# A change to a kernel

A Trainium2 kernel in raw Bass. Each change is traced through the code before it is run; then its result is given, and at the end why.

## The inputs

From the reference program:

~~~python
D_MODEL = 1024
BATCH = 1
SEQ = 1024
DEPTH = 1
CHUNK = 64
HEAD_DIM = 64
N_BRANCH = 4
BRANCH_WIDTH = D_MODEL // N_BRANCH
CONV_WIDTH = 3
SC_WIDTH = BRANCH_WIDTH
SB_HEADS = BRANCH_WIDTH // HEAD_DIM
SB_WIDTH = SB_HEADS * HEAD_DIM
SB_BLOCK = 128
RW_HEADS = BRANCH_WIDTH // HEAD_DIM
RW_WIDTH = RW_HEADS * HEAD_DIM
RW_DECAY_LORA = 64
RW_A_LORA = 64
RW_GATE_LORA = 128
RW_GN_EPS = 64e-5
RW_DECAY_SCALE = math.exp(-0.5)
SG_GROUPS = 4
SG_WIDTH = BRANCH_WIDTH
SG_GROUP_WIDTH = SG_WIDTH // SG_GROUPS
SG_CHUNK = 128
D_FF = ((8 * D_MODEL // 3 + 127) // 128) * 128
RMS_EPS = 1e-6
LN_EPS = 1e-5
SC_OFF = 0
SB_OFF = SC_OFF + 3 * SC_WIDTH
RW_OFF = SB_OFF + 3 * SB_WIDTH
RW_COLS = 3 * RW_WIDTH + RW_DECAY_LORA + RW_A_LORA + RW_GATE_LORA
SG_OFF = RW_OFF + RW_COLS
GATE_OFF = SG_OFF + 2 * SG_WIDTH
IN_COLS = GATE_OFF + N_BRANCH * D_MODEL
D_MIX = D_MODEL
A_HEAD_DIM = 64
A_HEADS = (D_MIX // 2) // A_HEAD_DIM
A_WIDTH = A_HEADS * A_HEAD_DIM
BLOCK = 128
B_HEADS = 8
def setup_inputs(seed=0):
    out = dict(first_inputs(seed))
    for name, value in second_inputs(seed + 1).items():
        if name != "x":
            out[name + "_2"] = value
    return out
def setup_inputs(seed=0):
    import zlib
    import numpy as np
    out = dict(_drawn_inputs(seed))
    spreads = {}
    factors = {'gate_b': 3.707,
     'rw_w2': 4.082,
     'rw_a0': 7.69,
     'rw_k_k': 8.0,
     'rw_k_a': 6.841,
     'rw_gn_g': 7.526,
     'rw_gn_b': 8.0,
     'sg_ln_g': 8.0,
     'sg_ln_b': 8.0,
     'sg_b': 6.434,
     'ffn_norm_g': 2.807,
     'rel_bias_2': 8.0,
     'norm_gain_2': 6.438,
     'a_q_gain_2': 8.0,
     'a_k_gain_2': 8.0,
     'q_c_gain_2': 8.0,
     'kv_c_gain_2': 8.0,
     'qn_gain_2': 8.0,
     'qr_gain_2': 8.0,
     'kn_gain_2': 8.0,
     'kr_gain_2': 8.0}
    for name, (base, spread) in spreads.items():
        noise = np.random.default_rng([zlib.crc32(name.encode()), seed]).standard_normal(out[name].shape)
        drawn = base * np.exp(spread * noise) if base else spread * noise
        out[name] = jnp.asarray(drawn.astype(out[name].dtype))
    for name, factor in factors.items():
        out[name] = (out[name] * factor).astype(out[name].dtype)
    return out
~~~

## The kernel

This version passes the check below. Parts that the changes do not touch are left out, as marked.

~~~python
import itertools
import math
from contextlib import ExitStack
import numpy as np
import concourse.bass as bass
from concourse import mybir
P = 128
T = 1024
D = 1024
KT = D // P
HALF = 512
NB = T // P
# ... lines 13 to 34 left out
FR = mybir.dt.float32r
# ... lines 36 to 39 left out
for _name, _count in (("mix_g", 8), ("gate_b", 32), ("sc_w", 6), ("mu", 8), ("w0", 2), ("a0", 2),
                      ("k_k", 2), ("k_a", 2), ("r_k", 2), ("gn_g", 2), ("gn_b", 2), ("ffn_g", 8), ("fin_g", 8), ("g2", 8),
# ... lines 42 to 52 left out
T_FFN = 72
T_IN2 = T_FFN + FT
T_UKV = T_IN2 + 24
# ... lines 56 to 62 left out
P_WO = P_BR + 32
P_FFN = P_WO + 8
P_IN2 = P_FFN + 8 * 6
# ... lines 66 to 77 left out
def outs_through(t):
# ... lines 79 to 82 left out
    if t < T_FFN:
        return P_WO + (t - T_WO + 1)
    if t < T_IN2:
        c, b = down_block(t)
        return P_FFN + 8 * c + (2 if c < 5 else 4) * (b + 1)
# ... lines 88 to 92 left out
def down_block(t):
    n = t - T_FFN
    return (n // 4, n % 4) if n < 20 else (5, n - 20)
QUADS = ("B11", "T1", "T2", "T3", "B21", "T4", "B22")
# ... lines 97 to 111 left out
MERGE_ORDER = [(0, 0), (0, 1), (1, 0), (1, 1), (0, 2), (1, 2), (0, 3), (1, 3)] + \
    [(d, n) for d in range(2, KT) for n in range(4)]
def merge_adds(q):
    return sum(n > 0 for _, n in MERGE_ORDER[:q + 1])
PRM_DMAS = 15 + 6 + 2
PAR_DMAS = 2 + 6
SEMS = (
    "w_split", "prm_clear", "prm_in", "rel_in", "par_in", "h_ready", "x_out", "gate_ready",
    "y_split", "p_ready", "bias_rows", "bias_out", "at_s", "q_split", "kv_split", "pos_in",
    "at_pt_copied0", "at_pt_copied1", "out_taken", "consts", "wsg_copied", "wsg_ready", "masks", "rk_m", "rk_p", "rk_lv",
    "merge_add", "quads", "causal", "square", "square_used", "col_t", "cols", "x_t",
    "v_turned", "v_taken", "sg_normed", "sg_mixed", "sg_done", "sb_z", "sb_pt_copied",
    "sb_cut", "sb_pt", "sb_y_free", "sb_y", "sb_run",
    "rk_z", "rk_th", "rk_lora", "rk_sig", "rk_kk1", "rk_square", "rk_ss", "rk_max", "rk_rinv", "rk_cum",
    "rk_exp", "rk_bonus", "rk_bonus_p", "rk_vb", "rk_prep", "rk_xg", "rk_mats", "rk_mats_taken",
    "rk_m_p", "rk_x", "rk_x_added", "rk_tok_t", "rk_tok0", "rk_tok1", "rk_diag", "rk_post", "rk_post0",
    "rk_post1", "rk_chain", "rk_local", "rk_state", "rk_y", "rk_y_sb", "rk_yc", "rk_yc_sb", "rk_yc_sq", "rk_var",
    "rk_var_ln", "rk_rstd", "rk_g", "rk_y_done",
    "g_split", "h_split", "bias_p", "n2_sq", "n2_ss", "n2_q", "at_z", "at_o_taken", "at_o",
    "at_p", "at_pt", "at_root", "at_half_gated", "rot", "sines",
    "hn_sq", "hn_ss", "rot_used", "rope_mid", "hn_rt", "mix_high", "c_high", "tiles",
    "out_t", "w_high", "root", "high", "x_turned", "tok_root", "x_scaled", "sc_done", "sg_var", "sg_root",
    "sb_e", "sb_p", "c_first", "silu", "g_raw", "g_high", "angles", "x_normed", "p_free0", "p_free1",
    "x_acc", "scaled", "m_split", "conv_mid", "n2_rt", "mix_split", "w_loaded0", "w_loaded1", "x_in0", "x_in1",
    "gate_stored0", "gate_stored1", "gate_in0", "gate_in1", "gate_in2", "gate_in3", "x_back0",
    "x_back1", "table_in0", "table_in1", "table_in2", "stored0", "stored1", "pool_own", "act_own", "dve_own",
)
SECOND_USE = {
    "xs_high": ("rk_m_p", 20), "xs_raw": ("rk_x", 20), "xs_sum": ("rk_x_added", 20), "x_split": ("rk_tok_t", 8),
    "up_sum": ("rk_mats", 10), "up_high": ("rk_mats_taken", 10), "up_low": ("rk_lv", 10), "up_p": ("rk_p", 20),
    "up_t1": ("rk_kk1", 2), "up_q": ("rk_ss", 2), "up_u3": ("rk_max", 2), "up_c22": ("rk_rinv", 2),
    "up_c21": ("rk_cum", 2), "up_c12": ("rk_exp", 6), "up_free": ("rk_vb", 2), "g_stored0": ("rk_bonus", 2),
# ... lines 144 to 150 stand in the diff
                  sg_ln_b, sg_w, sg_b, sg_out, w_o, ffn_norm_g, w_up, ffn_conv_w, w_down,
                  final_norm_g, positions_2, rel_bias_2, norm_gain_2, w_in_2, a_q_gain_2,
                  a_k_gain_2, q_c_gain_2, w_uq_2, kv_c_gain_2, w_ukv_2, qn_gain_2, qr_gain_2,
                  kn_gain_2, kr_gain_2, w_out_2, bucket_table, rope_freq, out):
    x_spill = nc.dram_tensor("x_spill", [P, KT, T], F32, kind="Internal").ap()
    gates_spill = nc.dram_tensor("gates_spill", [32, P, T], F32, kind="Internal").ap()
    g_spill = nc.dram_tensor("g_spill", [FT, P, T], F32, kind="Internal").ap()
    bias_spill = nc.dram_tensor("bias_spill", [HEADS_A, 1152], F32, kind="Internal").ap()
    with ExitStack() as ctx:
        base = [-(-nc.sbuf_base // 32) * 32]
        def at(name, shape, dtype, offset):
            return nc.alloc_sbuf_tensor_at(name, shape, dtype, offset=offset)
        def fixed(name, shape, dtype=F32):
            size = int(np.prod(shape[1:])) * 4
            h = at(name, shape, dtype, base[0])
            base[0] += -(-size // 32) * 32
            return h
        ident = fixed("ident", [P, P])
        ones = fixed("ones", [P, P])
        head_ones = fixed("head_ones", [P, P])
        cos_t = at("cos_t", [P, T], F32, base[0])
        sum_2 = cos_t
        masks = fixed("masks", [P, NB * 2, C])
        rope_turn = at("rope_turn", [P, P], F32, base[0])
        group_sel = fixed("group_sel", [4, 2, P])
        col = fixed("col", [P, NCOL])
        k_a_rest = fixed("k_a_rest", [P, 2])
        a_q_scaled = fixed("a_q_scaled", [P, 1])
        q_scaled = fixed("q_scaled", [P, 2])
        sin_t = at("sin_t", [P, T], F32, base[0])
        up_scale = sin_t
        fin_scale = sin_t
# ... lines 183 to 270 left out
        m_hi = at("m_hi", [P, KT, T], FR, X0)
        m_lo = at("m_lo", [P, KT, T], FR, A0 + 32 * K)
        x_back = at("x_back", [P, 2, T], F32, H0 + 56 * K)
        x_mid = at("x_mid", [P, KT, T], F32, A0)
        first_place = {"B11": H0, "T1": H0 + 16 * K}
        rest = [X0 + 4 * K * n for n in range(8)] + [A0 + 32 * K + 4 * K * n for n in range(7)]
        def quad_place(quad, j):
            if quad in first_place:
                return first_place[quad] + 4 * K * j
            n = QUADS.index(quad) - 2
            return rest[3 * n + j - 1] if j else H0 + 32 * K + 4 * K * n
        x_quad = {(quad, j): (at(f"x_hi_{quad}_{j}", [P, HALF], FR, quad_place(quad, j)),
                              at(f"x_lo_{quad}_{j}", [P, HALF], FR, quad_place(quad, j) + 2 * K))
                  for quad in QUADS for j in range(4)}
# ... lines 285 to 344 left out
        past = {name: first for name, (_, first) in SECOND_USE.items()}
# ... lines 346 to 350 left out
        def pcol(name, n=0):
            c = ROWS[name] + n
            return col[:, c:c + 1]
        def raw_block(slot, k, a=0, b=None):
            n = 1024 // k
            return w_raw[:, slot, 0:k * n].rearrange("p (k c) -> p k c", k=k)[:, :, a:b]
        def weight_dmas(t):
# ... lines 358 to 367 left out
            if t < T_FFN:
# ... lines 369 to 413 left out
        def slot(p):
            if P_FFN <= p < P_IN2 and p % 4 >= 2:
                return sm[:, 2 * (p % 2):2 * (p % 2) + 2, :].rearrange("p a b -> p (a b)")
            if P_BR <= p < P_BR + EARLY:
                return sm[:, 2:4, :].rearrange("p a b -> p (a b)")
            return gp[:, p % 2, :]
# ... lines 420 to 429 left out
        def w_slot(n):
# ... lines 431 to 433 left out
            c = slice(HALF * (r % 2), HALF * (r % 2) + HALF)
# ... lines 435 to 442 left out
        def slot_frees(p):
            return frees_before(p - 2 if P_FFN + 2 <= p < P_IN2 else p)
# ... lines 445 to 483 left out
        def _(sp):
            wait = Waits(sp, None)
            def load_weights(t):
                if t >= 2:
                    sp.wait_ge(s["w_split"], t - 1)
# ... lines 489 to 495 left out
            rows = [("gate_b", gate_b[0]), ("sc_w", sc_conv_w[0]),
                    ("mu", rw_mu[0]), ("w0", rw_w0[0]), ("a0", rw_a0[0]), ("k_k", rw_k_k[0]),
                    ("k_a", rw_k_a[0]), ("r_k", rw_r_k[0]), ("gn_g", rw_gn_g[0]), ("gn_b", rw_gn_b[0]), ("ffn_g", ffn_norm_g[0]),
# ... lines 499 to 531 left out
            for t in range(2, T_GATE + 2):
                load_weights(t)
                if t == 4:
                    wait("bias_rows")
                    sp.dma_start(bias_spill, bias_vec[:, :]).then_inc(s["bias_out"], 16)
# ... lines 537 to 572 left out
            def spill_mid(d):
                p = P_WO + d
                sp.wait_ge(s[f"p_free{p % 2}"], frees_before(p) + 1)
                sp.dma_start(x_spill[:, d, :], x_mid[:, d, :]).then_inc(s[f"mid_out{d % 4}"], 16)
            sp.wait_ge(s["p_ready"], P_WO)
            for d in range(KT):
# ... lines 579 to 583 left out
                else:
                    sp.wait_ge(s["w_split"], T_FFN - 1 + d - (KT - 2))
# ... lines 586 to 595 left out
            def load_mid(d):
                sp.dma_start(x_mid[:, d, :], x_spill[:, d, :]).then_inc(s[f"mid_in{d // 2}"], 16)
            for p in range(FT):
# ... lines 599 to 602 left out
                elif p == FT - 2:
                    sp.wait_ge(s["up_low"], past["up_low"] + 7 * (FT - 1))
                    load_weights(T_FFN)
                    load_weights(T_FFN + 1)
# ... lines 607 to 626 left out
            for c in range(6):
                for b in range(4 if c < 5 else 2):
                    load_weights(T_FFN + 2 + 4 * c + b)
                    if 4 * c + 4 + b < FT:
                        load_g(4 * c + 4 + b)
            for t in range(T_IN2 + 2, T_UKV):
                load_weights(t)
                if t == T_IN2 + 12:
                    sp.wait_ge(s["x_normed"], KT)
                    sp.dma_start(x_spill, x_mid[:, :, :]).then_inc(s["x_out"], 16)
# ... lines 637 to 642 left out
            sp.wait_ge(s["bias_out"], 16)
            sp.wait_ge(s["w_split"], T_UKV)
            load_table(0, table_0)
            sp.wait_ge(s["p_ready"], P_LATENT)
# ... lines 647 to 677 left out
        def _(pool):
# ... lines 679 to 695 left out
            def split_weights(t):
                pool.wait_ge(s[f"w_loaded{t % 2}"], loaded_value(t))
                if T_FFN <= t < T_FFN + 2:
                    pool.wait_ge(s["up_p"], past["up_p"] + 7 * FT - (1 - t % 2) * 2)
                elif t >= 2:
                    pool.wait_ge(s["p_ready"], outs_through(t - 2))
# ... lines 702 to 707 left out
                pool.tensor_tensor(w_lo[:, t % 2, 0:n], w_raw[:, t % 2, 0:n], w_hi[:, t % 2, 0:n].bitcast(F32),
                                   ALU.subtract).then_inc(s["w_split"], 1)
# ... lines 710 to 861 left out
            for t in range(T_FFN, T_IN2 + 1):
# ... lines 863 to 876 left out
            pool.wait_ge(s["w_split"], T_UQ + 1)
# ... lines 878 to 880 left out
            k_roped(1, slice(32, C))
# ... lines 882 to 888 left out
            pool.wait_ge(s["w_split"], T_UQ + 2)
            pool.wait_ge(s["tiles"], 5)
            pool.wait_ge(s["n2_q"], 11 + 4)
            k_roped(0, slice(C, C + 32))
# ... lines 893 to 914 left out
        def _(pe):
            wait = Waits(pe, None)
            def product(p, weights, rows, hi, lo, k0=0, split=None, low=None, halves=(0, 1), both=False):
                n = len(weights)
                for half in halves:
                    c = slice(HALF * half, HALF * half + HALF)
                    o = slot(p)[0:rows, c]
                    for k, (wh, wl) in enumerate(weights):
                        if split and (half == 0 or both):
                            wait(split)
                        pe.matmul(o, wh, hi[:, k0 + k, c], start=(k == 0), stop=False)
                        pe.matmul(o, wh, lo[:, low[k] if low else k0 + k, c], start=False, stop=False)
                        mm = pe.matmul(o, wl, hi[:, k0 + k, c], start=False, stop=(k == n - 1))
                return mm
            def ring(t, a, b):
                return w_hi[:, t % 2, a:b], w_lo[:, t % 2, a:b]
            def whole(t, p, hi, lo, split=None, both=False):
                pe.wait_ge(s["w_split"], t + 1)
                if p >= 2:
                    pe.wait_ge(s[f"p_free{p % 2}"], slot_frees(p))
                product(p, [ring(t, P * k, P * k + P) for k in range(8)], P, hi, lo, split=split, both=both) \
                    .then_inc(s["p_ready"], 1)
            def follow(t, p, hi, lo, signal, late=0):
                pe.wait_ge(s["w_split"], t + 1)
                pe.wait_ge(s[f"p_free{p % 2}"], slot_frees(p) - late)
                for k in range(KT):
                    wait(signal)
                    wh, wl = ring(t, P * k, P * k + P)
                    for half in range(2):
                        c = slice(HALF * half, HALF * half + HALF)
                        o = slot(p)[:, c]
                        pe.matmul(o, wh, hi[:, k, c], start=(k == 0), stop=False)
                        pe.matmul(o, wh, lo[:, k, c], start=False, stop=False)
                        mm = pe.matmul(o, wl, hi[:, k, c], start=False, stop=(k == KT - 1))
                mm.then_inc(s["p_ready"], 1)
            def x_sums(e):
                pe.wait_ge(s["x_acc"], 6 * e + 6)
                pe.wait_ge(s["square"], KT * (e + 1))
                for half in range(2):
                    c = slice(HALF * half, HALF * half + HALF)
# ... lines 955 to 1013 left out
            def sg_mix(b):
# ... lines 1015 to 1019 left out
                for n in range(4):
                    tt = 4 * half + n
                    c = slice(P * n, P * n + P)
# ... lines 1023 to 1075 left out
            for g in range(32):
                pe.wait_ge(s["w_split"], T_GATE + g + 1)
                if g >= 2:
                    pe.wait_ge(s["gate_ready"], g - 1)
                for half in range(2):
                    mm = product(T_GATE + g, [ring(T_GATE + g, P * k, P * k + P) for k in range(8)], P, h_hi, h_lo,
                                 halves=(half,))
                    if half:
                        mm.then_inc(s["p_ready"], 1)
# ... lines 1085 to 1091 left out
            def rk_lora(ft):
                for half in range(2):
                    c = slice(HALF * half, HALF * half + HALF)
# ... lines 1095 to 1131 left out
            def part(q):
                return slice(C * q, C * q + C)
            def rk_products(ft, o, lhs, rhs):
                for u in range(NB):
                    for q in range(2):
                        for hh in range(2):
                            c = slice(P * u + C * q, P * u + C * q + C)
# ... lines 1139 to 1205 left out
            def rk_rounds(ft, beside):
                pe.wait_ge(s["rk_mats_taken"], 5 * ft + 3)
                for n in range(1, 6):
# ... lines 1209 to 1219 left out
                    for hh in range(2):
# ... lines 1221 to 1223 left out
                        for u in range(NB):
                            c = slice(C * u, C * u + C)
# ... lines 1226 to 1235 left out
            def merge(d, n, halves=(0, 1)):
                t, q = T_BR + d, MERGE_ORDER.index((d, n))
                p = P_BR + q
                if halves[0] == 0:
                    pe.wait_ge(s["w_split"], t + 1)
# ... lines 1241 to 1243 left out
                for half in halves:
                    c = slice(HALF * half, HALF * half + HALF)
                    o = slot(p)[:, c]
                    for k in range(2):
                        if d == 0 and half == 0:
                            wait("y_split")
                        wh, wl = ring(t, 256 * n + P * k, 256 * n + P * k + P)
                        hi, lo = y_hi[2 * n + k], y_lo[2 * n + k]
                        pe.matmul(o, wh, hi[:, c], start=(k == 0), stop=False)
                        pe.matmul(o, wh, lo[:, c], start=False, stop=False)
                        mm = pe.matmul(o, wl, hi[:, c], start=False, stop=(k == 1))
                if halves[-1] == 1:
                    mm.then_inc(s["p_ready"], 1)
# ... lines 1257 to 1307 left out
                if ch < NCH - 1:
                    for ft in range(2):
                        for hh in range(2):
                            mm = pe.matmul(state_place(ch)[part(hh), ft, :],
                                           s_step[ft][part(hh), q, u, :], s_all[part(hh), ch, ft, :],
                                           start=False, stop=True, skip_group_check=True)
                    mm.then_inc(s["rk_chain"], 1)
                for ft in range(2):
                    for hh in range(2):
                        mm = pe.matmul(gp[part(hh), ft, HALF * q + C * u:HALF * q + C * u + C], s_all[part(hh), ch, ft, :],
                                       zr[part(hh), ft, C * ch:C * ch + C], start=False, stop=True,
                                       skip_group_check=True)
                if ch < NCH - 1:
                    rk_local(ch + 1)
            mm.then_inc(s["rk_y"], 1)
            for ft in range(2):
                pe.wait_ge(s["rk_y_sb"], ft + 1)
                if ft == 1:
                    p = P_BR + EARLY - 1
                    pe.wait_ge(s[f"p_free{p % 2}"], frees_before(p) + 1)
                head_sum(y_sb[ft], 2 * ft, "rk_yc", center)
            for ft in range(2):
                if ft == 0:
                    merge(0, 1)
                pe.wait_ge(s["rk_yc_sb"], ft + 1)
                head_sum(yc_sq[ft], 2 * ft, "rk_var")
            merge(1, 0)
            for ft in range(2):
                pe.wait_ge(s["rk_var_ln"], ft + 1)
                pe.wait_ge(s["rk_xg"], 1)
                head_sum(zr[:, 7, :], 2 * ft, "rk_g", lora[:, 1, P * ft:P * ft + P])
# ... lines 1339 to 1351 stand in the diff
                elif p == 1 and i == 2:
                    pe.wait_ge(s["root"], 1)
                elif p >= 2 and i in (0, 2):
                    pe.wait_ge(s["up_free"], past["up_free"] + (2 * (p - 2) + (2 if i == 0 else 1)))
                if i == 4:
                    pe.wait_ge(s["up_t1"], past["up_t1"] + p + 1)
                elif i == 5:
                    pe.wait_ge(s["up_u3"], past["up_u3"] + p + 1)
                elif i == 6:
                    pe.wait_ge(s["up_c22"], past["up_c22"] + p + 1)
                o = up_bank(p, i)
                hi, lo = w_slot(n)
                for j in range(4):
                    xh, xl = x_quad[QUADS[i], j]
                    wh, wl = hi[:, P * j:P * j + P], lo[:, P * j:P * j + P]
                    pe.matmul(o, wh, xh[:, :], start=(i < 4 and j == 0), stop=False, skip_group_check=True)
                    pe.matmul(o, wh, xl[:, :], start=False, stop=False, skip_group_check=True)
                    mm = pe.matmul(o, wl, xh[:, :], start=False, stop=(j == 3), skip_group_check=True)
                mm.then_inc(s["up_p"], 1)
            for p in range(FT):
                for i in range(7):
                    up_product(p, i)
                    if p == 0 and i == 3:
                        x_sums(0)
            for c in range(6):
                for d in range(KT):
                    p = P_FFN + 8 * c + d
                    n = down_tiles(c)
                    t = T_FFN + (4 * c + d // 2 if c < 5 else 20 + d // 4)
                    pe.wait_ge(s["w_split"], t + 1)
                    if p < P_FFN + 4:
                        pe.wait_ge(s["up_free"], past["up_free"] + (2 * FT - (2 if d < 2 else 0)))
                    pe.wait_ge(s[f"p_free{p % 2}"], slot_frees(p))
                    for k in range(n):
# ... lines 1386 to 1388 left out
                        wh, wl = ring(t, a, a + P)
                        hi, lo = g_tile[c % 2][k]
                        for half in range(2):
                            cols = slice(HALF * half, HALF * half + HALF)
                            o = slot(p)[:, cols]
                            pe.matmul(o, wh, hi[:, cols], start=(k == 0), stop=False)
                            pe.matmul(o, wh, lo[:, cols], start=False, stop=False)
                            mm = pe.matmul(o, wl, hi[:, cols], start=False, stop=(k == n - 1))
                    mm.then_inc(s["p_ready"], 1)
            def turn_rope(view, place):
                for half in range(2):
                    c = slice(HALF * half, HALF * half + HALF)
# ... lines 1401 to 1490 left out
            def scores_a(j, hh, qb, o, a, m):
                rows = slice(C * hh, C * hh + C)
# ... lines 1493 to 1496 left out
            pe.wait_ge(s["w_split"], T_UKV + 1)
            def latent(n):
                kind, j = LATENT[n]
                p = P_LATENT + n
                if kind == "r":
                    pe.wait_ge(s["w_split"], T_UQ + 1)
                    pe.wait_ge(s["q_split"], 2)
                elif kind == "q" and j:
                    pe.wait_ge(s["w_split"], T_UQ + 2)
                pe.wait_ge(s[f"p_free{p % 2}"], frees_before(p))
                if kind == "t":
                    pe.wait_ge(s["n2_q"], 11 + 5 + j)
                    for half in range(2):
                        c = slice(HALF * half, HALF * half + HALF)
                        mm = pe.matmul(gp[:, p % 2, c], rope_turn[:, :], q_rope[:, j, c], start=True, stop=True)
                elif kind == "k":
                    mm = product(p, [ring(T_UKV, P * j, P * j + P)], P, ckv_hi, ckv_lo)
                elif kind == "v":
                    wh, wl = ring(T_UKV, HALF, 2 * HALF)
                    for half in range(2):
                        o, c = gp[:, p % 2, HALF * half:HALF * half + HALF], slice(P * (2 * j + half), P * (2 * j + half) + P)
                        pe.matmul(o, ckv_hi[:, 0, c], wh, start=True, stop=False)
                        pe.matmul(o, ckv_lo[:, 0, c], wh, start=False, stop=False)
                        mm = pe.matmul(o, ckv_hi[:, 0, c], wl, start=False, stop=True)
                else:
                    t, c = (T_UQ, P * j) if kind == "r" else (T_UQ, 256) if j == 0 else (T_UQ + 1, P * (j - 1))
                    mm = product(p, [ring(t, 384 * k + c, 384 * k + c + P) for k in range(2)], P, cq_hi, cq_lo)
                mm.then_inc(s["p_ready"], 1)
# ... lines 1525 to 1544 left out
            def scores_b(j, hh, qb, o, a, m):
                rows = slice(0, P if hh else DQK)
# ... lines 1547 to 1561 left out
            for d in range(KT):
                t, p = T_OUT + d, P_OUT + d
                pe.wait_ge(s["w_split"], t + 1)
                pe.wait_ge(s[f"p_free{p % 2}"], frees_before(p))
                product(p, [ring(t, P * k, P * k + P) for k in MIX_ORDER], P, mix_hi, mix_lo,
                        split="mix_split" if d == 0 else None, low=MIX_ORDER).then_inc(s["p_ready"], 1)
# ... lines 1568 to 1571 left out
        def _(act):
# ... lines 1573 to 1575 left out
            def x_high(k, gain):
                act.activation(h_hi[:, k, :], x_mid[:, k, :], ACT.Copy, scale=gain).then_inc(s["high"], 1)
            def x_squared(e, k):
                ring = 2 if e == 0 else 4
                if k >= ring:
                    act.wait_ge(s["x_acc"], 6 * e + max(1, k - ring))
                act.activation(x_square(e, k), x_mid[:, k, :], ACT.Square,
# ... lines 1583 to 1598 left out
            for i in range(16):
                half, k = divmod(i, KT)
                wait("h_ready")
                act.activation(h_hi[:, k, HALF * half:HALF * half + HALF], sm[:, i % 4, :], ACT.Copy,
                               scale=pcol("mix_g", k)).then_inc(s["high"], 1)
            for t in range(T_GATE):
# ... lines 1605 to 1607 left out
                act.wait_ge(s["p_ready"], t + 1)
# ... lines 1609 to 1615 left out
                elif n < 4:
                    act.wait_ge(s["bias_out"], 16)
# ... lines 1618 to 1628 left out
            def gate(g):
                act.wait_ge(s["p_ready"], T_GATE + g + 1)
                if g >= 2:
                    act.wait_ge(s[f"gate_stored{g % 2}"], 16 * (g // 2))
                act.activation(gate_out[:, g % 2, :], gp[:, g % 2, :], ACT.Sigmoid, bias=pcol("gate_b", g)) \
                    .then_inc(s["gate_ready"], 1)
            def sb_sigmoids(m, c):
# ... lines 1636 to 1638 left out
                for hh in range(2):
                    wait("sb_z")
                    cols = slice(HALF * c, HALF * c + w)
# ... lines 1642 to 1662 left out
            def rk_block(i):
                j = RW_ORDER[i]
                act.wait_ge(s["p_ready"], P_RW + i + 1)
                act.activation(zr[:, j, :], gp[:, i % 2, :], ACT.Copy, scale=small[:, 64 + j:65 + j]) \
                    .then_inc(s["rk_z"], 1)
            def sigmoids(ft):
                act.wait_ge(s["rk_lora"], ft + 1)
                act.activation(rk_f[ft][:, :], sm[:, 0:2, :].rearrange("p a b -> p (a b)"), ACT.Sigmoid,
                               bias=pcol("w0", ft)).then_inc(s["rk_sig"], 1)
                act.activation(rk_a[ft][:, :], sm[:, 2:4, :].rearrange("p a b -> p (a b)"), ACT.Sigmoid,
                               bias=pcol("a0", ft)).then_inc(s["rk_sig"], 1)
# ... lines 1674 to 1730 left out
            def high_weights(t):
                act.wait_ge(s[f"w_loaded{t % 2}"], loaded_value(t))
                act.wait_ge(s["p_ready"], outs_through(t - 2))
# ... lines 1734 to 1743 left out
            for ft in range(2):
                act.wait_ge(s["rk_var"], ft + 1)
                act.activation(y_rstd[ft][:, :], sm[:, 2 * ft:2 * ft + 2, :].rearrange("p a b -> p (a b)"),
                               ACT.Ln, bias=GN_EPS, scale=1.0 / C).then_inc(s["rk_var_ln"], 1)
                act.wait_ge(s["rk_var_ln"], ft + 1)
# ... lines 1749 to 1752 left out
            for d in range(KT):
                if d < KT - 1:
                    high_weights(T_BR + d + 2)
                act.wait_ge(s["merge_add"], merge_adds(MERGE_ORDER.index((d, 3))))
                act.copy(m_hi[:, d, :], merged[:, d % 2, :]).then_inc(s["high"], 1)
            logs_and_exps()
            act.wait_ge(s["cols"], 3)
            wait.after(act.activation(fin_weight, fin_weight, ACT.Ln))
            wait.after(act.activation(fin_weight, fin_weight, ACT.Exp, scale=0.5))
            t0, t1 = slice(0, HALF), slice(HALF, T)
            def quad_high(quad, j, src, gain=1.0):
                act.activation(x_quad[quad, j][0][:, :], src, ACT.Copy, scale=gain).then_inc(s["xs_high"], 1)
            def first_raw(j):
                act.wait_ge(s["x_split"], past["x_split"] + (2 * j if j else 1))
                act.wait_ge(s[f"mid_out{j}"], past[f"mid_out{j}"] + 16)
                act.wait_ge(s["square"], j + 1)
                act.activation(x_mid[:, j, t0], x_mid[:, j, t0], ACT.Copy, scale=pcol("ffn_g", j)) \
                    .then_inc(s["xs_raw"], 1)
                act.wait_ge(s["xs_sum"], past["xs_sum"] + j + 1)
                quad_high("T1", j, x_mid[:, j, t1])
            def weight_high(n):
                p, i = divmod(n, 7)
                act.wait_ge(s[f"up_in{p % 2}"], past[f"up_in{p % 2}"] + 32 * (p // 2 + 1))
                if i in (1, 2, 3, 6):
                    act.wait_ge(s["up_sum"], past["up_sum"] + 4 * p + (0, 1, 2, 3, 0, 0, 4)[i])
                if n < 4:
                    act.wait_ge(s["p_ready"], P_WO + 7 + n // 2)
                elif n < WRING:
                    act.wait_ge(s["x_split"], past["x_split"] + 13)
                else:
                    act.wait_ge(s["up_p"], past["up_p"] + n - WRING + 1)
# ... lines 1784 to 1789 stand in the diff
                x_squared(0, d)
                if 1 <= d <= 4:
                    first_raw(d - 1)
                if d == 4:
                    act.wait_ge(s["xs_sum"], past["xs_sum"] + 6)
                    quad_high("T2", 0, x_mid[:, 0, t1])
                    quad_high("T3", 0, x_mid[:, 0, t0])
                    quad_high("B21", 0, x_mid[:, 4, t0], pcol("ffn_g", 4))
                    act.wait_ge(s["xs_sum"], past["xs_sum"] + 7)
                    quad_high("T4", 0, x_mid[:, 4, t0])
                    quad_high("B22", 0, x_mid[:, 4, t1], pcol("ffn_g", 4))
                if d == 6:
                    weight_high(0)
                    weight_high(1)
            def first_product(p):
                act.wait_ge(s["up_p"], past["up_p"] + 7 * p + 1)
                if p:
                    act.wait_ge(s["up_q"], past["up_q"] + p)
                else:
# ... lines 1809 to 1823 stand in the diff
            weight_high(5)
            weight_high(6)
            act.wait_ge(s["xs_sum"], past["xs_sum"] + 16)
            for j in range(1, 4):
                quad_high("T4", j, x_mid[:, 4 + j, t0])
            weight_high(7)
            for j in range(1, 4):
                quad_high("B22", j, x_mid[:, 4 + j, t1], pcol("ffn_g", 4 + j))
            weight_high(8)
            x_rooted(0)
            def tap(n, m, p):
                c = ROWS["conv"] + 2 * FT * n + FT * m + p
                return col[:, c:c + 1]
            def first_tap(p, m):
                act.wait_ge(s["scaled"], 2 * p + (2 - m))
                if p >= 2:
                    if m:
                        act.wait_ge(s[f"g_stored{p % 2}"], past[f"g_stored{p % 2}"] + 16 * (p // 2))
                    else:
                        act.wait_ge(s["g_raw"], p - 1)
                act.activation(hid[p % 2][m][:, :], up_view(p, m), ACT.Copy, scale=tap(2, m, p)) \
                    .then_inc(s["c_first"], 1)
            def gate_silu(p):
                act.wait_ge(s["up_free"], past["up_free"] + 2 * (p + 1))
                act.activation(hid[p % 2][0][:, :], hid[p % 2][0][:, :], ACT.Silu).then_inc(s["silu"], 1)
            def g_high(f):
                c, k = divmod(f, 4)
                act.wait_ge(s[f"g_in{f % 2}"], past[f"g_in{f % 2}"] + 16 * (f // 2 + 1))
                if c == 0:
                    act.wait_ge(s["up_p"], past["up_p"] + 7 * FT - 6 + k // 2)
                elif c == 1:
                    act.wait_ge(s["up_p"], past["up_p"] + 7 * FT)
                else:
                    act.wait_ge(s["p_ready"], P_FFN + 8 * (c - 1))
# ... lines 1858 to 1955 left out
            for n in range(len(LATENT) + 1):
                p = P_LATENT + n
                if n < len(LATENT) and LATENT[n][0] in "vr":
                    kind, j = LATENT[n]
                    act.wait_ge(s["p_ready"], p + 1)
# ... lines 1961 to 1981 left out
        def _(dve):
            wait = Waits(dve, "dve_own")
            def x_low(k, gain):
                wait("high")
                dve.scalar_tensor_tensor(h_lo[:, k, :], x_mid[:, k, :], gain, h_hi[:, k, :].bitcast(F32),
# ... lines 1987 to 1999 left out
            for i in range(16):
                half, k = divmod(i, KT)
                c = slice(HALF * half, HALF * half + HALF)
                wait("high")
                dve.scalar_tensor_tensor(h_lo[:, k, c], sm[:, i % 4, :], pcol("mix_g", k), h_hi[:, k, c].bitcast(F32),
# ... lines 2005 to 2016 left out
            wait.after(dve.tensor_scalar(a_q_scaled[:, :], pcol("a_q"), -0.125, None, ALU.mult))
# ... lines 2018 to 2023 left out
            for n, name in enumerate(("qn", "qr")):
                wait.after(dve.tensor_scalar(q_scaled[:, n:n + 1], pcol(name), -DQK ** -0.5, None, ALU.mult))
# ... lines 2026 to 2056 left out
            def gate_mixed(b):
                ft, half = divmod(b, 2)
                c = slice(HALF * half, HALF * half + HALF)
# ... lines 2060 to 2066 left out
            for n in range(2):
                t = IN_ORDER.index(4 + n)
                dve.wait_ge(s["p_ready"], t + 1)
# ... lines 2070 to 2074 left out
                wait.after(dve.tensor_scalar(acc, cx, pcol("sc_w", 4 + n), None, ALU.mult))
                for shift in (1, 2):
                    wait.after(dve.scalar_tensor_tensor(
                        acc[:, shift:T], cx[:, 0:T - shift], pcol("sc_w", 4 - 2 * shift + n),
# ... lines 2079 to 2093 left out
            def rk_shift(i):
                j, done = RW_ORDER[i], f"p_free{i % 2}"
                dve.wait_ge(s["rk_z"], i + 1)
                dve.scalar_tensor_tensor(zr[:, j, 1:T], gp[:, i % 2, 0:T - 1], pcol("mu", j), zr[:, j, 1:T],
# ... lines 2098 to 2105 left out
            def prep_kk(ft):
                dve.tensor_scalar(rk_kk[:, :], zr[:, 2 + ft, :], pcol("k_k", ft), None, ALU.mult) \
                    .then_inc(s["rk_kk1"], 1)
                dve.wait_ge(s["rk_kk1"], ft + 1)
            def prep_decay(ft):
# ... lines 2111 to 2114 left out
                wait.after(dve.tensor_scalar(rk_b[ft][:, :], rk_a[ft][:, :], pcol("k_a", ft), k_a_rest[:, ft:ft + 1],
# ... lines 2116 to 2118 left out
            def prep_keys(ft):
# ... lines 2120 to 2126 left out
                dve.scalar_tensor_tensor(e, zq, pcol("r_k", ft), zk, ALU.mult, ALU.mult).then_inc(s["rk_bonus"], 1)
# ... lines 2128 to 2136 left out
            def prep_ends(ft):
# ... lines 2138 to 2141 left out
                dve.tensor_scalar(rk_vb[ft], rk_vb[ft], pcol("gn_b", ft), None, ALU.add)
# ... lines 2143 to 2234 left out
            def merge_low(d):
                wait("high")
                dve.tensor_tensor(m_lo[:, d, :], merged[:, d % 2, :], m_hi[:, d, :].bitcast(F32),
                                  ALU.subtract).then_inc(s["m_split"], 1)
            def gate_product(q):
# ... lines 2240 to 2243 left out
                dve.wait_ge(s["p_ready"], p + 1)
# ... lines 2245 to 2248 left out
                dve.tensor_tensor(o, slot(p), gate_place(d, n)[:, :], ALU.mult).then_inc(s[f"p_free{p % 2}"], 1)
# ... lines 2250 to 2266 left out
            def normed(ft):
                dve.wait_ge(s["rk_rstd"], ft + 1)
                wait.after(dve.tensor_tensor(yc[ft], yc[ft], y_rstd[ft][:, :], ALU.mult))
                wait.after(dve.scalar_tensor_tensor(yc[ft], yc[ft], pcol("gn_g", ft), rk_vb[ft], ALU.mult, ALU.add))
# ... lines 2271 to 2280 left out
                gate_product(4 + ft)
            for q in range(6, 4 * KT):
                gate_product(q)
            merge_low(KT - 1)
            t0, t1 = slice(0, HALF), slice(HALF, T)
            made = itertools.count(1)
            def quad_low(quad, j, src, gain=None):
                dve.wait_ge(s["xs_high"], past["xs_high"] + next(made))
                hi, lo = x_quad[quad, j]
                if gain is None:
                    ins = dve.tensor_tensor(lo[:, :], src, hi[:, :].bitcast(F32), ALU.subtract)
                else:
                    ins = dve.scalar_tensor_tensor(lo[:, :], src, gain, hi[:, :].bitcast(F32), ALU.mult, ALU.subtract)
                ins.then_inc(s["x_split"], 1)
            def first_sum(j):
                dve.wait_ge(s["xs_raw"], past["xs_raw"] + j + 1)
                dve.scalar_tensor_tensor(x_mid[:, j, t1], x_mid[:, j, t1], pcol("ffn_g", j), x_mid[:, j, t0],
                                         ALU.mult, ALU.subtract).then_inc(s["xs_sum"], 1)
                quad_low("T1", j, x_mid[:, j, t1])
            def middle_sums(j, n):
                b = 4 + j
                dve.scalar_tensor_tensor(x_mid[:, j, t1], x_mid[:, b, t1], pcol("ffn_g", b), x_mid[:, j, t1],
                                         ALU.mult, ALU.subtract).then_inc(s["xs_sum"], 1)
                dve.wait_ge(s["xs_sum"], past["xs_sum"] + n + 1)
                dve.tensor_tensor(x_mid[:, j, t0], x_mid[:, j, t1], x_mid[:, j, t0], ALU.subtract) \
                    .then_inc(s["xs_sum"], 1)
                dve.wait_ge(s["xs_sum"], past["xs_sum"] + n + 2)
            def last_sum(j):
                b = 4 + j
                dve.wait_ge(s["square"], b + 1)
                dve.wait_ge(s[f"mid_out{b % 4}"], past[f"mid_out{b % 4}"] + 32)
                dve.scalar_tensor_tensor(x_mid[:, b, t0], x_mid[:, b, t0], pcol("ffn_g", b), x_mid[:, j, t1],
# ... lines 2313 to 2318 stand in the diff
                    .then_inc(s[f"p_free{p % 2}"], 1)
                dve.wait_ge(s[f"p_free{p % 2}"], frees_before(p) + 1)
                if d < 4:
                    quad_low("B11", d, x_mid[:, d, t0], pcol("ffn_g", d))
                if 1 <= d <= 4:
                    first_sum(d - 1)
                if d == 4:
                    middle_sums(0, 4)
                    quad_low("T2", 0, x_mid[:, 0, t1])
                    quad_low("T3", 0, x_mid[:, 0, t0])
                    quad_low("B21", 0, x_mid[:, 4, t0], pcol("ffn_g", 4))
                    dve.wait_ge(s["x_split"], past["x_split"] + 11)
                    last_sum(0)
                    dve.wait_ge(s["xs_sum"], past["xs_sum"] + 7)
                    quad_low("T4", 0, x_mid[:, 4, t0])
# ... lines 2334 to 2344 stand in the diff
                last_sum(j)
            dve.wait_ge(s["xs_sum"], past["xs_sum"] + 16)
            for j in range(1, 4):
                quad_low("T4", j, x_mid[:, 4 + j, t0])
            def tap(n, m, p):
                c = ROWS["conv"] + 2 * FT * n + FT * m + p
                return col[:, c:c + 1]
            def second_sum(p):
                dve.wait_ge(s["up_t1"], past["up_t1"] + p + 1)
                dve.wait_ge(s["up_p"], past["up_p"] + 7 * p + 3)
                dve.tensor_tensor(up_q[:, :], up_t1[:, :], up_bank(p, 2), ALU.add).then_inc(s["up_q"], 1)
            def later_sums(p):
                dve.wait_ge(s["up_q"], past["up_q"] + p + 1)
                dve.wait_ge(s["up_p"], past["up_p"] + 7 * p + 4)
                dve.tensor_tensor(up_u3[:, :], up_q[:, :], up_bank(p, 3), ALU.add).then_inc(s["up_u3"], 1)
                dve.wait_ge(s["up_u3"], past["up_u3"] + p + 1)
                dve.tensor_tensor(up_bank(p, 2), up_u3[:, :], up_bank(p, 1), ALU.add).then_inc(s["up_c22"], 1)
            def scaled(p, m):
                v = up_view(p, m)
                dve.tensor_tensor(v, v, up_scale[:, :], ALU.mult).then_inc(s["scaled"], 1)
            def last_sums(p):
                dve.wait_ge(s["up_p"], past["up_p"] + 7 * p + 6)
                dve.tensor_tensor(up_bank(p, 5), up_q[:, :], up_bank(p, 5), ALU.add).then_inc(s["up_c21"], 1)
                if p == 0:
                    dve.wait_ge(s["root"], 1)
                dve.wait_ge(s["up_c22"], past["up_c22"] + p + 1)
                dve.wait_ge(s["up_c21"], past["up_c21"] + p + 1)
                scaled(p, 1)
                dve.wait_ge(s["up_p"], past["up_p"] + 7 * p + 7)
                dve.tensor_tensor(up_bank(p, 6), up_q[:, :], up_bank(p, 6), ALU.add).then_inc(s["up_c12"], 1)
                dve.wait_ge(s["up_c12"], past["up_c12"] + p + 1)
# ... lines 2376 to 2395 left out
            for p in range(FT):
# ... lines 2397 to 2400 left out
                if p == 0:
                    for j in range(1, 4):
                        quad_low("B22", j, x_mid[:, 4 + j, t1], pcol("ffn_g", 4 + j))
# ... lines 2404 to 2413 left out
            for c in range(6):
                for d in range(KT):
                    p = P_FFN + 8 * c + d
                    dve.wait_ge(s["p_ready"], p + 1)
# ... lines 2418 to 2421 left out
                    dve.tensor_tensor(x_mid[:, d, :], x_mid[:, d, :], slot(p), ALU.add).then_inc(s[f"p_free{p % 2}"], 1)
# ... lines 2423 to 2429 left out
            def n2_normed(i):
                dve.wait_ge(s["n2_rt"], i)
                tiles = ([(c_q[:, k, :], pcol("q_c", k)) for k in range(2)] if i == 1
                         else [(c_kv[:, :], pcol("kv_c"))] if i == 2 else [(k_rope[:, :], pcol("kr"))] if i == 3
                         else [(q_2[:, i - 4, :], a_q_scaled[:, :])] if i < 8 else [(k_2[:, i - 8, :], pcol("a_k"))])
# ... lines 2435 to 2444 left out
            for n in range(24):
                p = P_IN2 + n
                dve.wait_ge(s["p_ready"], p + 1)
# ... lines 2448 to 2466 left out
                elif 6 <= n < 10:
                    dve.wait_ge(s["root"], 3)
                    for k in range(2 * n - 12, 2 * n - 10):
                        dve.scalar_tensor_tensor(x_mid[:, k, :], x_mid[:, k, :], pcol("fin_g", k), fin_scale[:, :],
# ... lines 2471 to 2541 left out
            def head_normed(i):
# ... lines 2543 to 2551 left out
                tile, gain = (k_tile[:, j], pcol("kn")) if kind == "k" else (q_tile[j], q_scaled[:, 0:1])
                for hh in range(2):
                    rows = slice(C * hh, C * hh + C)
# ... lines 2555 to 2557 left out
            def q_roped(j, pieces):
                for r in pieces:
                    dve.wait_ge(s["n2_q"], 11 + 6 + 2 * j + r // 2 + 1)
                    rows = slice(32 * r, 32 * r + 32)
# ... lines 2562 to 2565 left out
            for n in range(len(LATENT) + 2):
                if n < len(LATENT):
# ... lines 2568 to 2570 left out
                    if kind in "kqt":
                        dve.wait_ge(s["p_ready"], p + 1)
# ... lines 2573 to 2596 left out
            for d in range(KT):
                p = P_OUT + d
                dve.wait_ge(s["p_ready"], p + 1)
# ... lines 2600 to 2638 left out
~~~

## The check

Each version is built for the chip and then run in the instruction-level simulator with its race detector on. The run must end, and the outputs must be finite and agree with the reference within bounds. A version can fail by a data race, a semaphore race, a deadlock, NaN or inf, wrong values, a read of memory that it has not written, or a refusal by the build. The simulator fills memory that was never written with NaN and refuses most reads of bytes that still belong to an earlier tile. The race detector takes semaphore waits and drains, with what follows from them, as order. Queue order serves between TensorE's matmuls and transposes, except in the row-tile case below; on another engine it does not order a compute instruction's write after an earlier compute instruction's read, whatever the distance. It also counts as data races, when nothing orders them, two engines on one PSUM bank and 32-partition quadrant, reads included; two matmuls from different row tiles of one tiling mode into one bank and quadrant; and two Pool instructions in which different Q7 cores both read or both write the same 16 partitions, the cores being counted from each operand's start partition. A wait on an engine's compute instruction covers its earlier compute instructions. Most reads of SBUF or PSUM bytes last written under another tensor's name are refused, padding included.

## Change 1, to the kernel above

~~~diff
--- before.py
+++ after.py
@@ -144,7 +144,7 @@
     "g_stored1": ("rk_prep", 2), "mid_out0": ("gate_in0", 128), "mid_out1": ("gate_in1", 128), "mid_out2": ("gate_in2", 128),
     "mid_out3": ("gate_in3", 128), "up_in0": ("gate_stored0", 256), "up_in1": ("gate_stored1", 256), "g_in0": ("x_in0", 48),
     "g_in1": ("x_in1", 32), "mid_in0": ("prm_in", 368), "mid_in1": ("par_in", 128), "mid_in2": ("rel_in", 32),
-    "mid_in3": ("bias_out", 16),
+    "wo_done": ("rk_var_ln", 2), "mid_in3": ("bias_out", 16),
 }
 def hybrid_layers(nc, x, mix_norm_g, w_in, gate_b, sc_conv_w, sc_out, sb_out, rw_mu, rw_w0, rw_w2,
                   rw_a0, rw_a2, rw_g2, rw_k_k, rw_k_a, rw_r_k, rw_gn_g, rw_gn_b, rw_out, sg_ln_g,
@@ -1339,13 +1339,25 @@
             for d, n in MERGE_ORDER[EARLY + 2:]:
                 merge(d, n)
             follow(T_WO, P_WO, m_hi, m_lo, "m_split")
-            for d in range(1, KT):
+            for d in range(1, KT - 1):
                 whole(T_WO + d, P_WO + d, m_hi, m_lo)
+            t, p = T_FFN - 1, P_FFN - 1
+            pe.wait_ge(s["w_split"], t + 1)
+            pe.wait_ge(s[f"p_free{p % 2}"], slot_frees(p))
+            for k in range(KT):
+                wh, wl = ring(t, P * k, P * k + P)
+                for half in range(2):
+                    c = slice(HALF * half, HALF * half + HALF)
+                    o = slot(p)[:, c]
+                    pe.matmul(o, wh, m_hi[:, k, c], start=(k == 0), stop=False)
+                    pe.matmul(o, wh, m_lo[:, k, c], start=False, stop=False)
+                    mm = pe.matmul(o, wl, m_hi[:, k, c], start=False, stop=(k == KT - 1))
+                mm.then_inc(s["wo_done" if k < KT - 1 else "p_ready"], 1)
             def up_product(p, i):
                 n = 7 * p + i
                 pe.wait_ge(s["up_low"], past["up_low"] + n + 1)
                 if p == 0:
-                    pe.wait_ge(s["x_split"], past["x_split"] + (6, 8, 16, 19, 22, 25, 28)[i])
+                    pe.wait_ge(s["x_split"], past["x_split"] + (6, 8, 19, 20, 22, 25, 28)[i])
                 if p == 0 and i < 4:
                     z = (0, 0, 1, 1)[i]
                     pe.wait_ge(s[f"p_free{z}"], frees_before(P_FFN + z))
@@ -1784,6 +1796,14 @@
                 act.copy(w_slot(n)[0], w_quad(n)).then_inc(s["up_high"], 1)
             for d in range(KT):
                 p = P_WO + d
+                if d == KT - 1:
+                    for quad, k in (("T2", 2), ("T3", 5), ("B21", 7)):
+                        act.wait_ge(s["wo_done"], past["wo_done"] + k)
+                        for j in range(1, 3 if k < 7 else 2):
+                            if k < 7:
+                                act.wait_ge(s["xs_sum"], past["xs_sum"] + 2 * j + (6 if quad == "T2" else 7))
+                            quad_high(quad, j, x_mid[:, 4 + j if k == 7 else j, t1 if quad == "T2" else t0],
+                                      pcol("ffn_g", 4 + j) if k == 7 else 1.0)
                 act.wait_ge(s[f"p_free{p % 2}"], frees_before(p) + 1)
                 if d < 4:
                     quad_high("B11", d, x_mid[:, d, t0], pcol("ffn_g", d))
@@ -1809,15 +1829,13 @@
                     act.wait_ge(s["x_split"], past["x_split"] + 17)
                 act.copy(up_t1[:, :], up_bank(p, 0)).then_inc(s["up_t1"], 1)
             act.wait_ge(s["p_ready"], P_FFN)
-            for j in range(1, 4):
-                act.wait_ge(s["xs_sum"], past["xs_sum"] + 2 * j + 6)
-                quad_high("T2", j, x_mid[:, j, t1])
+            act.wait_ge(s["xs_sum"], past["xs_sum"] + 12)
+            quad_high("T2", 3, x_mid[:, 3, t1])
             weight_high(2)
             act.wait_ge(s["xs_sum"], past["xs_sum"] + 13)
-            for j in range(1, 4):
-                quad_high("T3", j, x_mid[:, j, t0])
+            quad_high("T3", 3, x_mid[:, 3, t0])
             weight_high(3)
-            for j in range(1, 4):
+            for j in range(2, 4):
                 quad_high("B21", j, x_mid[:, 4 + j, t0], pcol("ffn_g", 4 + j))
             first_product(0)
             weight_high(4)
@@ -2313,6 +2331,12 @@
                                          ALU.mult, ALU.subtract).then_inc(s["xs_sum"], 1)
             for d in range(KT):
                 p = P_WO + d
+                if d == KT - 1:
+                    for j in range(1, 3):
+                        quad_low("T2", j, x_mid[:, j, t1])
+                    for j in range(1, 3):
+                        quad_low("T3", j, x_mid[:, j, t0])
+                    quad_low("B21", 1, x_mid[:, 5, t0], pcol("ffn_g", 5))
                 dve.wait_ge(s["p_ready"], p + 1)
                 dve.wait_ge(s[f"x_back{d % 2}"], 16 * (d // 2 + 3))
                 dve.tensor_tensor(x_mid[:, d, :], gp[:, p % 2, :], x_back[:, d % 2, :], ALU.add) \
@@ -2334,11 +2358,9 @@
                     quad_low("B22", 0, x_mid[:, 4, t1], pcol("ffn_g", 4))
                 if d > 4:
                     middle_sums(d - 4, 2 * d - 3)
-            for j in range(1, 4):
-                quad_low("T2", j, x_mid[:, j, t1])
-            for j in range(1, 4):
-                quad_low("T3", j, x_mid[:, j, t0])
-            for j in range(1, 4):
+            quad_low("T2", 3, x_mid[:, 3, t1])
+            quad_low("T3", 3, x_mid[:, 3, t0])
+            for j in range(2, 4):
                 quad_low("B21", j, x_mid[:, 4 + j, t0], pcol("ffn_g", 4 + j))
             dve.wait_ge(s["x_split"], past["x_split"] + 22)
             for j in range(1, 4):
~~~

### Trace

1. Hunks in order.
   - `SECOND_USE`: `"wo_done": ("rk_var_ln", 2)`, a new name on an old semaphore.
   - PE, last WO output: `whole` is replaced by a k-outer loop that increments `wo_done` for k 0..6 and `p_ready` at k = 7. The p = 0 thresholds on `x_split` become (6, 8, 19, 20, 22, 25, 28).
   - ACT, at d = 7: five `quad_high` calls (T2 1,2; T3 1,2; B21 1) move ahead of the `p_free` wait.
   - ACT, after the loop: T2 3, T3 3 and B21 2,3 remain.
   - DVE, at d = 7: the five matching `quad_low` calls move ahead of the `p_ready` wait; the leftovers follow the loop.

2. Semaphore base. `rk_var_ln` is incremented by the ACT `Ln` once per ft, so 2 in the printed lines, matching the base 2. Its waits are `rk_var_ln` ft+1 on ACT and on PE. Can a PE increment meet one of those waits? PE has itself waited for 2 before `rk_g`. ACT's own wait comes before its later `act.copy(m_hi...)`, which increments `high`; `merge_low` waits for that, and `follow` waits on `m_split` before the last product. So both old waits are ordered before the first `wo_done`. PE then raises the value from 2 to 9. The construction of the alias is in left-out lines; the other entries have the same form.

3. PE loop shape. `t = T_FFN - 1` = 71 and `p = P_FFN - 1` = P_WO + 7 are the values that d = 7 had. `slot(p)` falls through both conditions to `gp[:, p % 2, :]`. Each half is 512 fp32, which is one 2 KiB bank, and `start=(k == 0)` falls once per bank. Two groups are open at once, but in different banks. The Trainium skill's PSUM page clears the written bits only over the bank containing the output, so the second start does not touch the first half's bits. Across k = 0, 3 and 7 every bank receives three matmuls per k, and only k = 7 has stop. `p_ready` still rises by one on the final matmul, so later counts stand. The `w_split` wait and the `slot_frees` wait are both kept. `m_split` was consumed for all eight k by `follow`.

4. Which bytes do the early quads take? `m_hi` starts at X0 with 4 KiB per k. For T2, n = 0, so j = 1,2 are `rest[0]`, `rest[1]`: X0 and X0+4K, that is m_hi[0] and m_hi[1]. For T3, n = 1, so j = 1,2 are `rest[3]`, `rest[4]`: m_hi[3] and m_hi[4]. For B21, n = 2, so j = 1 is `rest[6]`: X0+24K, m_hi[6]. The waits are `past["wo_done"] + 2`, `+ 5` and `+ 7`. After 2, k = 0,1 are done; after 5, k = 0..4; after 7, k = 0..6. Each count covers the last k it overwrites, exactly.
   Earlier products read the same bytes. The Trainium skill's TensorE page says MATMULs start and complete in program order, so the count covers those too. DVE's low halves sit 2 KiB higher in the same 4 KiB places; each waits on `xs_high` for its own high, which follows the ACT wait. That closes the overwrite of `m_hi`.

5. The deferred quads: T2 3 is m_hi[2], T3 3 is m_hi[5], B21 2 is m_hi[7], and B21 3 is `rest[8]`, A0+32K, m_lo[0]. All come after ACT's `wait_ge(s["p_ready"], P_FFN)`. They are safe. No early quad touches `m_lo`.

6. Sources. `xs_sum` runs: four `first_sum` give 4; `middle_sums(0, 4)` gives 5, 6; `last_sum(0)` gives 7; d = 5 (n = 7) gives 8, 9; d = 6 gives 10, 11; d = 7 (n = 11) gives 12, 13. The ACT waits are T2: 2j+6 = 8, 10; T3: 2j+7 = 9, 11. They match the t1 write and then the t0 write of rows 1 and 2. T2 3 waits for 12 and T3 3 for 13. B21 1 reads `x_mid[:, 5, t0]`, written at d = 5 and covered by ACT's `p_free` wait of that trip. Its later overwrite by `last_sum(1)` follows the DVE wait for `x_split` 22. DVE reads of rows 1 and 2 follow the ACT high, which waited on the same sums.

7. Do the counted orders agree? `made` pairs each DVE low with an ACT high by position. Both engines reach 13 at B22 0. ACT then issues T2 1,2 (14, 15), T3 1,2 (16, 17), B21 1 (18), T2 3 (19), T3 3 (20), B21 2,3 (21, 22), T4 (23–25), B22 (26–28). DVE issues the same order. The PE needs are T2 complete at 19, T3 at 20, B21 at 22, T4 at 25 and B22 at 28, exactly the new tuple.

8. Unchanged thresholds. `first_product(0)` still waits for `x_split` 17. Before, 17 meant T2 1..3 and T3 1; now it means T2 1,2 and T3 1,2, with T2 3 missing. Could `up_t1` lie over something only T2 3 reads? Its placement is left out. The old count was one past T2 3 (then 16), so the value that required 17 was T3 1, which is now at 16 and still covered. A place over `x_mid[:, 1, t0]` fits; one over row 3's t1 would also be read by `last_sum(3)`, which neither version's 17 covers. The waits for 11 and 13 precede the reordering, and 22 names the same set as before. DVE's `up_q` and `up_u3` are written after `up_p` 3 and 4, which now imply 19 and 20, supersets of the former 16 and 19 sets. That leaves some dependence on a hidden address, but the printed counts support it.

9. Is there a cycle at d = 7? DVE waits `xs_high` 14 from ACT; ACT waits `wo_done` 2 from PE and `xs_sum` from DVE's d = 5, 6, already issued. PE waits `p_free` from DVE's d = 5 and `w_split` 72. Pool's split of tile 71 waits for `p_ready` through `outs_through(69)` = P_WO + 6. None needs DVE's d = 7. Earlier in ACT, `weight_high(0)` and `weight_high(1)` at d = 6 need of `p_ready` only P_WO + 7, the output of d = 6. DVE then waits for PE's last output, which needs neither ACT nor DVE any more. After the loop ACT has 18 available, so `first_product` needs only PE's B11 product. No cycle appears.

10. Weighing. The operands are those of the moved calls; engines and memories do not change. The riskiest new access is ACT's early write of T2, T3 and B21 quads over `m_hi` while PE still runs the last product; `act.wait_ge(s["wo_done"], past["wo_done"] + k)` with 2, 5 and 7 closes it. The remaining doubt is the unchanged 17 and left-out users of `x_split`. The forecast is a pass.

Verdict before the run: it passes the check (chance of passing: 88 in 100).

### Result

The version passed the check. It also gave the right result on a Trainium2 chip.

## Why change 1 passed

A near version failed with a data race:

~~~text
RaceCondition: Single-core race (core 0)
READ(x_mid_171) without proper synchronization with prior op WRITE(x_mid_171) which is DVE instruction #361, but this READ is only synchronized with DVE instructions through #360.
Prior Instruction I-19559 : DVE TensorTensor wait:S[rk_x_added]>=30 out=[dt.float32@x_mid_171_set+2048:[[8192, 128], [1, 512]]] in=[dt.float32@x_mid_171_set+2560:[[8192, 128], [1, 512]], dt.float32@x_mid_171_set+2048:[[8192, 128], [1, 512]]] op=AluOpType.subtract  update:S[rk_x_added]++1
[cut]
~~~

From that version to this one:

~~~diff
--- before.py
+++ after.py
@@ -1801,6 +1801,6 @@
                         act.wait_ge(s["wo_done"], past["wo_done"] + k)
                         for j in range(1, 3 if k < 7 else 2):
-                            if quad == "T2":
-                                act.wait_ge(s["xs_sum"], past["xs_sum"] + 2 * j + 6)
+                            if k < 7:
+                                act.wait_ge(s["xs_sum"], past["xs_sum"] + 2 * j + (6 if quad == "T2" else 7))
                             quad_high(quad, j, x_mid[:, 4 + j if k == 7 else j, t1 if quad == "T2" else t0],
                                       pcol("ffn_g", 4 + j) if k == 7 else 1.0)
~~~

The easiest break is the set of reads that moved ahead of the `p_free` wait. ACT now cuts T3 of rows 1 and 2 from `x_mid[:, j, t0]` at the start of its d = 7 trip, while the old code first waited for `xs_sum` 13, past every `middle_sums` write. Each `middle_sums(j, n)` counts n + 1 for its t1 write and n + 2 for its t0 write. Rows 1 and 2 (n = 7 and 9) give 8 and 10 for t1, 9 and 11 for t0. The line `past["xs_sum"] + 2 * j + (6 if quad == "T2" else 7)` asks for exactly these.

The near version waited on `xs_sum` only for T2. Its last wait there was 10, so T3 of row 1 (9) was covered by it and T3 of row 2 (11) was not. The message fits: the prior write is a DVE subtract behind `S[rk_x_added]>=30` (base 20 plus 10), into `x_mid` element 2048, row 2's t0, and the read is synchronized one DVE instruction short. The reader is cut from the message; likely it is `quad_high("T3", 2, ...)`.

The rule, from the check and the message, is that a read on another engine must be ordered after that very write, here by a wait for its count or a later one. The overwrite of `m_hi` is held by `wo_done` 2, 5 and 7, with the in-order completion of MATMULs that the Trainium skill's TensorE page states.

The trace in hindsight. The forecast was right. Step 6 decided the point on which the near version broke: it listed T3's needs as 9 and 11 and matched them to the new wait. Step 4 closed the other risk, the quads written over `m_hi` under a running product. Step 2 left the construction of the alias to lines that are left out, and step 8 rested on a guess about where `up_t1` lies, since its address is not printed. The pass shows no fault from either in this run, including the unchanged 17 in `first_product`, but it does not reveal that address.

To carry over. When reads are moved ahead of a wait that covered them all, recount for each read the semaphore value of the exact write it needs. Here the two halves of one row were written by successive increments, so the wait for one half fell one short for the other.
